# A change to a kernel

A Trainium2 kernel in Tile. Each change is traced through the code before it is run; then its result is given, and at the end why.

## The inputs

From the reference program:

~~~python
D_MODEL = 2048
BATCH = 1
SEQ = 256
DEPTH = 1
DEC_BATCH = 8
DEC_SEQ = 8
PAST_LEN = 2048
PAGE_SIZE = 128
N_HEADS = 4
D_QK = D_MODEL // 2
D_V = D_MODEL
DK_HEAD = D_QK // N_HEADS
DV_HEAD = D_V // N_HEADS
GATE_RANK = 16
GATE_NORMALIZER = 16
CHUNK = 16
D_POOL = D_MODEL // 2
POOL_GROUPS = 4
POOL_WINDOWS = (2, 4, 8, 16)
POOL_BUF = 15
POOL_IN_G = D_POOL // POOL_GROUPS
POOL_OUT_G = D_MODEL // POOL_GROUPS
N_IN = 2 * D_QK + 2 * D_V + D_POOL + 2 * D_MODEL + GATE_RANK
D_FF = ((8 * D_MODEL + 3 * 256 - 1) // (3 * 256)) * 256
EPS = 1e-6
kernel_name = "gla_pool_hybrid_adaln_decode_step"
_drawn_inputs = setup_inputs
def setup_inputs(seed: int = 0) -> dict:
    key = jax.random.key(seed)
    ks = jax.random.split(key, 24)
    f32 = jnp.float32
    nrm = lambda k, s, sc: jax.random.normal(k, s, f32) * sc
    return {
        "x_prompt": nrm(ks[0], (BATCH, SEQ, D_MODEL), 1.0),
        "x_sample": nrm(ks[1], (DEC_BATCH, DEC_SEQ, D_MODEL), 1.0),
        "state_gla": nrm(ks[2], (DEPTH, DEC_BATCH, N_HEADS, DK_HEAD, DV_HEAD), 1.0),
        "state_pool": nrm(ks[3], (DEPTH, DEC_BATCH, POOL_BUF, D_POOL), 1.0),
        "c_prompt": nrm(ks[4], (BATCH, D_MODEL), 1.0),
        "c_sample": nrm(ks[5], (DEC_BATCH, D_MODEL), 1.0),
        "w_ada": nrm(ks[6], (DEPTH, D_MODEL, 6 * D_MODEL), 0.5 * D_MODEL ** -0.5),
        "b_ada": nrm(ks[7], (DEPTH, 6 * D_MODEL), 0.02),
        "norm1_g": 1.0 + nrm(ks[8], (DEPTH, D_MODEL), 0.1),
        "w_in": nrm(ks[9], (DEPTH, D_MODEL, N_IN), D_MODEL ** -0.5),
        "w_a2": nrm(ks[10], (DEPTH, GATE_RANK, D_QK), GATE_RANK ** -0.5),
        "b_a": nrm(ks[11], (DEPTH, D_QK), 0.1),
        "gla_norm_g": 1.0 + nrm(ks[12], (DEPTH, DV_HEAD), 0.1),
        "w_pool": nrm(ks[13], (DEPTH, POOL_GROUPS, POOL_IN_G, POOL_OUT_G), POOL_IN_G ** -0.5),
        "pool_scale": 1.0 + nrm(ks[14], (DEPTH, D_MODEL), 0.1),
        "w_o": nrm(ks[15], (DEPTH, D_MODEL, D_MODEL), D_MODEL ** -0.5),
        "norm2_g": 1.0 + nrm(ks[16], (DEPTH, D_MODEL), 0.1),
        "w_gu": nrm(ks[17], (DEPTH, D_MODEL, 2 * D_FF), D_MODEL ** -0.5),
        "w_down": nrm(ks[18], (DEPTH, D_FF, D_MODEL), D_FF ** -0.5),
        "final_norm_g": 1.0 + nrm(ks[19], (D_MODEL,), 0.1),
    }
def setup_inputs(seed=0):
    import zlib
    import numpy as np
    out = dict(_drawn_inputs(seed))
    spreads = {}
    factors = {'gla_norm_g': 5.246, 'pool_scale': 3.734}
    for name, (base, spread) in spreads.items():
        noise = np.random.default_rng([zlib.crc32(name.encode()), seed]).standard_normal(out[name].shape)
        drawn = base * np.exp(spread * noise) if base else spread * noise
        out[name] = __import__('jax').numpy.asarray(drawn.astype(out[name].dtype))
    for name, factor in factors.items():
        out[name] = (out[name] * factor).astype(out[name].dtype)
    return out
~~~

## The kernel

This version passes the check below. Parts that the changes do not touch are left out, as marked.

~~~python
from contextlib import ExitStack
import numpy as np
import concourse.bacc as _bacc
import concourse.bass as bass
import concourse.tile as tile
from concourse import mybir
from concourse.masks import make_identity
from concourse.bass_utils import run_bass_kernel_spmd
F32 = mybir.dt.float32
F32R = mybir.dt.float32r
I32 = mybir.dt.int32
AF = mybir.ActivationFunctionType
ALU = mybir.AluOpType
AX = mybir.AxisListType
PSUM = bass.MemoryType.PSUM
DRAM = bass.MemoryType.DRAM
P = 128
TP, NB, LS = 256, 8, 8
TS = NB * LS
T = TP + TS
D = 2048
KT = D // P
FF = 5632
FT = FF // P
H, DK, DV = 4, 256, 512
WINDOWS = (2, 4, 8, 16)
PB = 15
EPS = 1e-6
# ... lines 29 to 35 stand in the diff
    m = 32 * (c // 32) + 15
    dq = ((s > m) & (s <= c)).astype(np.float32) - ((s > c) & (s <= m)).astype(np.float32)
    e = np.zeros((P, 4, 4), np.float32)
    for j in range(4):
# ... lines 40 to 43 left out
    after = (s > c).astype(np.float32)
# ... lines 45 to 64 left out
NM0, NM1, NMS = 272, 400, 128
CFW = NM0 + NM1 + NMS + 64
def body(tc, A):
    nc = tc.nc
# ... lines 69 to 76 stand in the diff
    uid = [0]
    def nm(s):
        uid[0] += 1
        return "%s_%d" % (s, uid[0])
    def misc():
        return pmisc.tile([P, 512], F32, tag="m", name=nm("pm"))
    V, S, G, PE = nc.vector, nc.scalar, nc.gpsimd, nc.tensor
# ... lines 84 to 89 left out
    cumr = cp.tile([P, NM0 + NM1 + NMS], F32R, name="cumr")
    M0, M1, MS = cumr[:, 0:NM0], cumr[:, NM0:NM0 + NM1], cumr[:TS, NM0 + NM1:NM0 + NM1 + NMS]
    epst = cp.tile([P, 1], F32, name="epst")
# ... lines 93 to 95 left out
    mod = cp.tile([P, 6 * KT, 9], F32, name="mod")
    scT = cp.tile([P, KT, 32], F32, name="scT")
    bada = cp.tile([P, 6 * KT], F32, name="bada")
    vec = cp.tile([P, 4 * KT + 4], F32, name="vec")
    N1G, N2G, FG, PSC, GNG = vec[:, 0:16], vec[:, 16:32], vec[:, 32:48], vec[:, 48:64], vec[:, 64:68]
    alr = cp.tile([17, T], F32, name="alr")
    def tr(out, in_):
        k = in_.shape[0]
        PE.transpose(out, in_, ident[:k, :k])
    def raw_chunk(src, nk, nn, pool=None, tag="raw", bufs=3):
# ... lines 106 to 119 stand in the diff
        PE.matmul(ps, lhsT=wlo, rhs=xhi, start=False, stop=stop)
    def proj(w, col, k0, k1, xh, xl):
# ... lines 122 to 134 stand in the diff
    wgu = A["w_gu"][0].rearrange("(kt p) n -> p kt n", p=P)
    wdn = A["w_down"][0].rearrange("(kt p) n -> p kt n", p=P)
    def ada(sec, b0, nb=2, pool=None, bufs=2):
        pool = pool or apool[0]
# ... lines 139 to 149 stand in the diff
        for i in range(nb):
            tr(pt[:, i * P:(i + 1) * P], sb[:, i * P:(i + 1) * P])
        dst = mod[:, blk:blk + nb, :]
        V.tensor_reduce(dst, pt[:, 0:w].rearrange("p (b j r) -> p b r j", b=nb, j=4)[:, :, 0:9, :],
                        axis=AX.X, op=ALU.add)
        bb = bada[:, blk:blk + nb].unsqueeze(2).broadcast_to([P, nb, 9])
        V.tensor_tensor(dst, dst, bb, op=ALU.add)
        if sec in (1, 4):
# ... lines 158 to 163 stand in the diff
        return mod[:, sec * KT + kt, 1:9].unsqueeze(2).broadcast_to([P, NB, LS])
    def s3(ap):
        return ap.rearrange("p (b t) -> p b t", t=LS)
    hh = [hp.tile([P, T], F32R, tag="hh%d" % k, name="hh%d" % k) for k in range(KT)]
    hl = [hp.tile([P, T], F32R, tag="hl%d" % k, name="hl%d" % k) for k in range(KT)]
    def hilo(hi, lo, x):
        S.copy(hi, x)
        V.tensor_sub(lo, x, hi.bitcast(F32))
    def affine(x, a, b, kt):
        V.tensor_scalar(x[:, 0:TP], x[:, 0:TP], modp(a, kt), modp(b, kt), op0=ALU.mult, op1=ALU.add)
        V.tensor_tensor(s3(x[:, TP:T]), s3(x[:, TP:T]), mods(a, kt), op=ALU.mult)
        V.tensor_tensor(s3(x[:, TP:T]), s3(x[:, TP:T]), mods(b, kt), op=ALU.add)
    xspill = dp.tile([KT, P, T], F32, name="xspill")
    mix = ExitStack()
    gp = mix.enter_context(tc.tile_pool(name="gp", bufs=1))
# ... lines 179 to 196 left out
        src = ps[:, :, 0:T]
# ... lines 198 to 209 left out
        if acc is not None or kind in "qkv":
            dst = getattr(g, kind)[:, 2 * i:2 * i + 2, :]
        if acc is not None or kind in "qkv":
# ... lines 213 to 221 left out
    def gates(g, kind, i, src):
# ... lines 223 to 226 left out
        sg = gp.tile([P, 2, T], F32, tag="sg", name=nm("sg"))
# ... lines 228 to 232 left out
    def units(h):
        return [("q", 0, OQ + DK * h), ("k", 0, OK_ + DK * h), ("v", 0, OV + DV * h),
                ("v", 1, OV + DV * h + 256), ("u", 0, OU + 256 * h),
                ("og", 0, OOG + DV * h), ("og", 1, OOG + DV * h + 256),
# ... lines 237 to 245 stand in the diff
        x2d = A["x_prompt"][0]
        V.memset(scT, 0.0)
        make_identity(nc, ident)
        pt = misc()
# ... lines 250 to 260 left out
        vr1 = xp.tile([4 * KT + 4, P], F32, name="vr1")
        for j, n in enumerate(("norm1_g", "norm2_g", "final_norm_g", "pool_scale")):
            a = A[n] if n == "final_norm_g" else A[n][0]
# ... lines 264 to 277 stand in the diff
            n = P if i < 2 else TS
            S.activation(junk[:n], xn[i][:n], AF.Square, accum_out=ssq[:n, i:i + 1])
        S.activation(ssq, ssq, AF.Sqrt, scale=1.0 / D, bias=epst)
# ... lines 281 to 283 left out
        for i in range(3):
            n = P if i < 2 else TS
            V.tensor_scalar(dg[:n, i, :n], ident[:n, :n], ssq[:n, i:i + 1], None, op0=ALU.mult)
# ... lines 287 to 317 stand in the diff
                nc.gpsimd.dma_start(msk, A["ci"])
                cum = xp.tile([P, NM0 + NM1 + NMS], F32, name="cum")
# ... lines 320 to 345 stand in the diff
    keP = lp.tile([P, 2, NB, 32], F32, name="keP")
    kdP = lp.tile([P, 2, NB, 32], F32R, name="kdP")
    vTP = lp.tile([P, 4, NB, 32], F32R, name="vTP")
    attT = lp.tile([P, 3, P], F32, name="attT")
    attP = lp.tile([P, 2, P], F32, name="attP")
    G.memset(qeP, 0.0)
    G.memset(keP, 0.0)
# ... lines 353 to 369 stand in the diff
            for s in range(2):
                PE.matmul(pa[:, DK * s:DK * s + DK], lhsT=alr[:, s * P:(s + 1) * P], rhs=wsl, start=True, stop=True)
            PE.matmul(pb[:TS, 0:DK], lhsT=alr[:, TP:T], rhs=wsl, start=True, stop=True)
# ... lines 373 to 387 left out
            for t, l, ps, hi, lo in pieces:
                S.copy(hi, l)
                V.tensor_sub(lo, l, hi.bitcast(F32))
            E["o"] = lp.tile([P, 4, T], F32, tag="EQK", name=nm("EQK"))
# ... lines 392 to 398 stand in the diff
                ds = slice(d * P, (d + 1) * P)
                for ps, rows, s, rhs, a, b in ((pa, P, 0, M0, 0, NM0), (pa, TS, 2, MS, NM0, NM0 + NMS),
                                               (pb, P, 1, M1, 0, NM1)):
                    PE.matmul(ps[:, a:b], lhsT=E["lgh"][:rows, s, ds], rhs=rhs, start=True, stop=False)
                    PE.matmul(ps[:, a:b], lhsT=E["lgl"][:rows, s, ds], rhs=rhs, start=False, stop=True)
                EQ, EK, EX = E["EQ"][:, d], E["EK"][:, d], E["EX"][:, d]
                i16 = 1.0 / 16.0
                for dst, sc in ((EQ, i16), (EK, -i16)):
                    S.activation(dst[:, 0:P], pa[:, 0:P], AF.Exp, scale=sc)
                    S.activation(dst[:, P:2 * P], pb[:, 0:P], AF.Exp, scale=sc)
                    S.activation(dst[:, TP:T], pa[:, NM0:NM0 + TS], AF.Exp, scale=sc)
                S.activation(EX[:, 0:144], pa[:, P:NM0], AF.Exp, scale=i16)
# ... lines 411 to 418 stand in the diff
                V.tensor_tensor(qeP[:, d, :, 0:LS], s3(EQ[:, d, TP:T]), s3(q[:, d, TP:T]), op=ALU.mult)
                kk = s3(k[:, d, TP:T])
                V.tensor_tensor(keP[:, d, :, 0:LS], s3(EK[:, d, TP:T]), kk, op=ALU.mult)
# ... lines 422 to 433 left out
            E["kdA"], E["q2"] = kq[:, 0], kq[:, 1]
            V.tensor_tensor(EX[:, :, 0:P], EX[:, :, 0:P], k[:, :, 0:P], op=ALU.mult)
            V.tensor_tensor(EX[:, :, 144:272], EX[:, :, 144:272], k[:, :, P:TP], op=ALU.mult)
# ... lines 437 to 443 stand in the diff
                v = s3(g.v[:, e, TP:T])
                for c in (0, 2):
# ... lines 446 to 452 stand in the diff
            for n in range(2):
                t = w4([P, 2, 3, 4, 32])
                base = 128 if n == 0 else 400
# ... lines 456 to 470 left out
            pb = misc()
            for d in range(2):
                PE.matmul(pb[:, 0:P], lhsT=E["EX"][:, d, 0:P], rhs=E["q2"][:, d], start=d == 0, stop=d == 1)
# ... lines 474 to 480 stand in the diff
                pt = misc()
                for e in range(4):
# ... lines 483 to 491 stand in the diff
                    tr(pt[:, e * P:(e + 1) * P],
# ... lines 493 to 499 stand in the diff
                tr(pt[:, d * P:(d + 1) * P], E["kdA"][:, d])
# ... lines 501 to 507 stand in the diff
                    tr(pt[:, gg * DK + d * P:gg * DK + (d + 1) * P],
# ... lines 509 to 515 stand in the diff
                for e in (2 * e2, 2 * e2 + 1):
                    po = pt[:, (e % 2) * TP:(e % 2) * TP + TP]
                    PE.matmul(po, lhsT=E["vn"][:, 0, e * P:(e + 1) * P],
                              rhs=attT[:, 0:2].rearrange("p a t -> p (a t)"), start=True, stop=False)
                    PE.matmul(po[:, P:TP], lhsT=E["vn"][:, 1, e * P:(e + 1) * P], rhs=attT[:, 2],
# ... lines 521 to 528 stand in the diff
                for s in range(2):
                    PE.matmul(pt, lhsT=E["kdn"][:, s, d * P:(d + 1) * P], rhs=E["vn"][:, s],
                              start=s == 0, stop=s == 1)
                t = lp.tile([P, DV], F32, tag="sf", name=nm("sf"))
# ... lines 533 to 540 stand in the diff
                for d in range(2):
                    PE.matmul(pt[:, 0:P], lhsT=keP[:, d, 4 * gg:4 * gg + 4, :].rearrange("p b r -> p (b r)"),
# ... lines 543 to 549 stand in the diff
                nc.gpsimd.dma_start(t, A["state_gla"][0, 4 * gg:4 * gg + 4, h, d * P:(d + 1) * P, :]
                                    .rearrange("b p e -> p b e"))
                E["S0", gg, d] = t
            return f
        def s_inter(gg, d):
            def f():
                if d == 0:
                    pt = E["oi"] = misc()
                    PE.matmul(pt, lhsT=attP[:, gg], rhs=E["vp"][:, gg].bitcast(F32), start=True, stop=False,
                              skip_group_check=True)
                pt = E["oi"]
                for j in range(4):
                    PE.matmul(pt[32 * j:32 * j + 32, :], lhsT=qeP[:, d, 4 * gg + j, :], rhs=E["S0", gg, d][:, j],
                              start=False, stop=d == 1, tile_position=(0, 32 * j), skip_group_check=True)
            return f
        def s_oback(gg):
            def f():
                t = lp.tile([P, DV], F32, tag="sf", name=nm("osn"))
                S.copy(t, E["oi"])
                p2 = misc()
                for e in range(4):
                    tr(p2[:, e * P:(e + 1) * P], t[:, e * P:(e + 1) * P])
                src = p2.rearrange("p (e j t) -> p e j t", e=4, t=32)
                for e in range(4):
                    V.tensor_copy(s3(E["o"][:, e, TP + 32 * gg:TP + 32 * gg + 32]), src[:, e, :, 0:LS])
            return f
        def s_state(gg, d, j0):
            def f():
                t = E["S0", gg, d]
                for j in (j0, j0 + 1):
                    pt = misc()
                    PE.matmul(pt, lhsT=E["kpn"][32 * j:32 * j + 32, gg, d * P:(d + 1) * P],
                              rhs=E["vp"][32 * j:32 * j + 32, gg], start=True, stop=True, tile_position=(32 * j, 0))
                    c = 4 * gg + j
                    V.scalar_tensor_tensor(t[:, j], t[:, j], E["dec"][:, d, c:c + 1], pt, op0=ALU.mult, op1=ALU.add)
                if j0 == 2:
# ... lines 586 to 602 stand in the diff
            sq = w4([P, 3, T])
            S.activation(acc, o[:, 0], AF.Square)
            S.activation(sq, o[:, 1:4], AF.Square)
# ... lines 606 to 608 left out
            PE.matmul(pt[:, 0:T], lhsT=ones, rhs=acc, start=True, stop=True)
            rs = acc
            S.activation(rs, pt[:, 0:T], AF.Sqrt, scale=1.0 / DV, bias=epst)
# ... lines 612 to 618 stand in the diff
        E = {}
        st = []
        u = g.u
        def s_sp():
            E["sp"] = lp.tile([NB * PB, 256], F32, tag="sp", name=nm("sp"))
            nc.gpsimd.dma_start(E["sp"], A["state_pool"][0, :, :, 256 * h:256 * h + 256].rearrange("b r c -> (b r) c"))
        st.append(s_sp)
        def s_hist():
            G.memset(u[:, :, 0:PB], 0.0)
            _, us = u_parts(g)
            pt = misc()
            for f in range(2):
                tr(pt[:, f * P:f * P + NB * PB], E["sp"][:, f * P:(f + 1) * P])
            for f in range(2):
                V.tensor_copy(us[:, f, :, 0:PB], pt[:, f * P:f * P + NB * PB].rearrange("p (b r) -> p b r", r=PB))
# ... lines 634 to 640 stand in the diff
            for f in range(2):
                tr(pt[0:TS, f * P:(f + 1) * P], cm[:, f])
                tr(pt[0:PB, 256 + f * P:256 + (f + 1) * P], u[:, f, UEP - PB:UEP])
# ... lines 644 to 650 left out
        def s_win():
# ... lines 652 to 663 left out
            up, us = u_parts(g)
# ... lines 665 to 671 left out
            dh = lp.tile([P, 2, T], F32R, tag="dh", name=nm("dh"))
            dl = lp.tile([P, 2, T], F32R, tag="dl", name=nm("dl"))
            hilo(dh, dl, d)
# ... lines 675 to 689 stand in the diff
                                           op0=ALU.mult, op1=ALU.mult)
        return st, [s_y]
    def merge_step(g, E):
        def f():
            for e in range(4):
                o = E["o"][:, e]
                V.tensor_tensor(o, o, g.og[:, e], op=ALU.mult)
                V.tensor_tensor(g.gb[:, e], o, g.gb[:, e], op=ALU.add)
        return f
    queue = []
    def pump(n):
        for _ in range(min(n, len(queue))):
            queue.pop(0)()
# ... lines 703 to 724 stand in the diff
        for ui, (kind, i, col) in enumerate(units(h)):
            if kind == "og" and i == 0:
                pump(len(queue))
                new_gates(g)
            ps = proj(win, col, 0, KT, hh, hl)
            evac(ps, g, kind, i, None)
            if kind == "u":
                pump(len(queue))
# ... lines 733 to 739 stand in the diff
    mh = [hp.tile([P, T], F32R, tag="hh%d" % k, name="mh%d" % k) for k in range(KT)]
    ml = [hp.tile([P, T], F32R, tag="hl%d" % k, name="ml%d" % k) for k in range(KT)]
    for k in range(KT):
        hilo(mh[k], ml[k], merged[k // 4][:, k % 4])
    mix.close()
    fp = ctx.enter_context(tc.tile_pool(name="fp", bufs=1))
    x1 = [fp.tile([P, T], F32, name="x1_%d" % k) for k in range(KT)]
    for k in range(KT):
        nc.sync.dma_start(x1[k], xspill[k])
    acc = fp.tile([P, T], F32, tag="acc", name="acc1")
    def sq_acc(acc, k, first):
        if first:
            S.activation(acc, x1[k], AF.Square)
        else:
            sq = fp.tile([P, T], F32, tag="sq", bufs=2, name=nm("sq"))
            S.activation(sq, x1[k], AF.Square)
            V.tensor_tensor(acc, acc, sq, op=ALU.add)
    def residual(ps, i, k, sec):
        V.scalar_tensor_tensor(x1[k][:, 0:TP], ps[:, i, 0:TP], modp(sec, k), x1[k][:, 0:TP],
                               op0=ALU.mult, op1=ALU.add)
# ... lines 760 to 775 stand in the diff
        rs = fp.tile([P, T], F32, tag="rs", name=nm("rs"))
# ... lines 777 to 808 stand in the diff
                k = 2 * ui + i
                residual(ps, i, k, 5)
                if pi == 1:
# ... lines 812 to 821 left out
    pt = misc()
# ... lines 823 to 831 left out
    for a in range(3):
        n = P if a < 2 else TS
        for c in range(2):
# ... lines 835 to 839 left out
            dst = A["y_p"][0, a * P:(a + 1) * P] if a < 2 else ys
# ... lines 841 to 847 left out
def kernel(**inputs):
    arrays = {n: np.ascontiguousarray(inputs[n]) for n in INS}
    arrays["cf"], arrays["ci"] = shape_constants()
    nc = _bacc.Bacc("TRN2", target_bir_lowering=False, num_devices=1)
    A = {n: nc.dram_tensor(n, a.shape, mybir.dt.from_np(a.dtype), kind="ExternalInput").ap()
# ... lines 853 to 859 stand in the diff
~~~

## The check

Each version is built for the chip and then run in the instruction-level simulator with its race detector on. The run must end, and the outputs must be finite and agree with the reference within bounds. A version can fail by a data race, a semaphore race, a deadlock, NaN or inf, wrong values, a read of memory that it has not written, or a refusal by the build. The simulator fills memory that was never written with NaN and refuses most reads of bytes that still belong to an earlier tile. Tile gives a tile its slot at its first write; tiles of one tag take their slots in the order in which the code first writes them, while other ready work may be reordered; a deadlock over slots is found when the kernel is built.

## Change 1, to the kernel above

~~~diff
--- before.py
+++ after.py
@@ -29,7 +29,10 @@
 OQ, OK_, OV, OOG, OU, OGA, OGB, OAL = 0, 1024, 2048, 4096, 6144, 7168, 9216, 11264
 UEP = PB + TP
 UEW = UEP + NB * (PB + LS)
-SLICES = ((0, 1), (1, 2), (2, 4), (4, 8), (8, 12), (12, 16))
+PSY = 12
+WB = 5
+AB = 3
+SLICES = ((0, 2), (2, 4), (4, 8), (8, 16))
 def shape_constants():
     s = np.arange(P)[:, None]
     c = np.arange(P)[None, :]
@@ -69,8 +72,10 @@
     ctx = ExitStack()
     cp = ctx.enter_context(tc.tile_pool(name="cp", bufs=1))
     wp = ctx.enter_context(tc.tile_pool(name="wp", bufs=3))
-    hp = ctx.enter_context(tc.tile_pool(name="hp", bufs=1))
+    hcx = ExitStack()
+    hp = hcx.enter_context(tc.tile_pool(name="hp", bufs=1, side="right"))
     acx = ExitStack()
+    acx.callback(lambda: None)
     pmain = ctx.enter_context(tc.tile_pool(name="pmain", bufs=2, space=PSUM))
     pmisc = ctx.enter_context(tc.tile_pool(name="pmisc", bufs=4, space=PSUM))
     dp = ctx.enter_context(tc.tile_pool(name="dp", bufs=1, space=DRAM))
@@ -106,14 +111,21 @@
         t = (pool or wp).tile([P, nk, nn], F32, tag=tag, bufs=bufs, name=nm("raw"))
         nc.sync.dma_start(t, src)
         return t
-    def split(raw, shape):
-        hi = wp.tile(shape, F32R, tag="whi", name=nm("whi"))
-        lo = wp.tile(shape, F32R, tag="wlo", name=nm("wlo"))
+    def split(raw):
+        n = raw.shape[2]
+        hi = wp.tile([P, 512 // n, n], F32R, tag="whi", bufs=WB, name=nm("whi"))
+        lo = wp.tile([P, 512 // n, n], F32R, tag="wlo", bufs=WB, name=nm("wlo"))
+        hi, lo = hi[:, 0:raw.shape[1]], lo[:, 0:raw.shape[1]]
         S.copy(hi, raw)
         V.tensor_sub(lo, raw, hi.bitcast(F32))
         return hi, lo
     def split_chunk(src, nk, nn):
-        return split(raw_chunk(src, nk, nn), [P, nk, nn])
+        raw = raw_chunk(src, nk, nn)
+        step = 512 // nn
+        for k in range(0, nk, step):
+            hi, lo = split(raw[:, k:min(k + step, nk)])
+            for j in range(hi.shape[1]):
+                yield k + j, hi[:, j], lo[:, j]
     def mm3(ps, whi, wlo, xhi, xlo, start, stop):
         PE.matmul(ps, lhsT=whi, rhs=xhi, start=start, stop=False)
         PE.matmul(ps, lhsT=whi, rhs=xlo, start=False, stop=False)
@@ -122,13 +134,33 @@
         ps = pmain.tile([P, 2, 512], F32, tag="pm", name=nm("ps"))
         for c0 in range(k0, k1, 4):
             nk = min(4, k1 - c0)
-            whi, wlo = split_chunk(w[:, c0:c0 + nk, col:col + 256], nk, 256)
-            for j in range(nk):
+            for j, whi, wlo in split_chunk(w[:, c0:c0 + nk, col:col + 256], nk, 256):
                 kt = c0 + j
                 for i in range(2):
-                    mm3(ps[:, i, :T], whi[:, j, i * P:(i + 1) * P], wlo[:, j, i * P:(i + 1) * P],
+                    mm3(ps[:, i, :T], whi[:, i * P:(i + 1) * P], wlo[:, i * P:(i + 1) * P],
                         xh[kt], xl[kt], kt == k0, kt == k1 - 1)
         return ps
+    def projs(wcols, k0, k1, xh, xl):
+        pp = [pmain.tile([P, 2, 512], F32, tag="pm", name=nm("ps")) for _ in wcols]
+        for c0 in range(k0, k1, 4):
+            nk = min(4, k1 - c0)
+            for ps, (w, col) in zip(pp, wcols):
+                for j, whi, wlo in split_chunk(w[:, c0:c0 + nk, col:col + 256], nk, 256):
+                    kt = c0 + j
+                    for i in range(2):
+                        mm3(ps[:, i, :T], whi[:, i * P:(i + 1) * P], wlo[:, i * P:(i + 1) * P],
+                            xh[kt], xl[kt], kt == k0, kt == k1 - 1)
+        return pp
+    def proj2(w, col, k0, k1, xh, xl):
+        pp = [pmain.tile([P, 2, 512], F32, tag="pm", name=nm("ps")) for _ in range(2)]
+        for c0 in range(k0, k1, 2):
+            nk = min(2, k1 - c0)
+            for j, whi, wlo in split_chunk(w[:, c0:c0 + nk, col:col + 512], nk, 512):
+                kt = c0 + j
+                for i in range(4):
+                    mm3(pp[i // 2][:, i % 2, :T], whi[:, i * P:(i + 1) * P], wlo[:, i * P:(i + 1) * P],
+                        xh[kt], xl[kt], kt == k0, kt == k1 - 1)
+        return pp
     wada = A["w_ada"][0].rearrange("(kt p) n -> p kt n", p=P)
     win = A["w_in"][0].rearrange("(kt p) n -> p kt n", p=P)
     wo = A["w_o"][0].rearrange("(kt p) n -> p kt n", p=P)
@@ -139,11 +171,13 @@
         blk = sec * KT + b0
         w = nb * P
         ps = misc()
-        for c in range(4):
-            raw = raw_chunk(wada[:, 4 * c:4 * c + 4, blk * P:(blk + nb) * P], 4, w, pool, "araw", bufs)
-            for j in range(4):
-                PE.matmul(ps[32 * j:32 * j + 32, 0:w], lhsT=scT[:, 4 * c + j, :], rhs=raw[:, j, :],
-                          start=c == 0, stop=c == 3, tile_position=(0, 32 * j))
+        step = 8 // nb
+        for k0 in range(0, KT, step):
+            raw = raw_chunk(wada[:, k0:k0 + step, blk * P:(blk + nb) * P], step, w, pool, "araw", bufs)
+            for i in range(step):
+                j, r = (k0 + i) % 4, (k0 + i) // 4
+                PE.matmul(ps[32 * j:32 * j + 32, 0:w], lhsT=scT[:, k0 + i, :], rhs=raw[:, i, :],
+                          start=r == 0, stop=r == 3, tile_position=(0, 32 * j))
         sb = pool.tile([P, w], F32, tag="adasb", name=nm("adasb"))
         S.copy(sb, ps[:, 0:w])
         pt = misc()
@@ -158,6 +192,55 @@
             g = N1G if sec == 1 else N2G
             V.tensor_scalar(dst, dst, 1.0, None, op0=ALU.add)
             V.tensor_tensor(dst, dst, g[:, b0:b0 + nb].unsqueeze(2).broadcast_to([P, nb, 9]), op=ALU.mult)
+    ada_q = [(s, b) for s in (4, 2, 3, 5) for b in range(0, KT, 4)]
+    ada_raw = {}
+    ada_ps = []
+    def ada_load(c):
+        if c < 8 * len(ada_q) and c not in ada_raw:
+            sec, b = ada_q[c // 8]
+            col = (sec * KT + b) * P
+            ada_raw[c] = raw_chunk(wada[:, 2 * (c % 8):2 * (c % 8) + 2, col:col + 512], 2, 512, apool[0], "araw", AB)
+    def ada_step():
+        n = len(ada_done)
+        sec, b = ada_q[n // 4]
+        r = n % 4
+        ada_done.append(n)
+        for c in range(2 * n, 2 * n + 2):
+            ada_load(c)
+        if r == 0:
+            ada_ps[:] = [misc()]
+        ps = ada_ps[0]
+        for j in range(4):
+            PE.matmul(ps[32 * j:32 * j + 32, :], lhsT=scT[:, 4 * r + j, :], rhs=ada_raw[2 * n + j // 2][:, j % 2, :],
+                      start=r == 0, stop=r == 3, tile_position=(0, 32 * j))
+        for c in range(2 * n + 2, 2 * n + 2 + AB):
+            ada_load(c)
+        if r < 3:
+            return
+        pt = misc()
+        for q in range(2):
+            sb = apool[0].tile([P, 2 * P], F32, tag="adasb", name=nm("adasb"))
+            S.copy(sb, ps[:, 2 * q * P:2 * (q + 1) * P])
+            for i in range(2):
+                tr(pt[:, (2 * q + i) * P:(2 * q + i + 1) * P], sb[:, i * P:(i + 1) * P])
+        blk = sec * KT + b
+        V.tensor_reduce(mod[:, blk:blk + 4, :], pt.rearrange("p (b j r) -> p b r j", b=4, j=4)[:, :, 0:9, :],
+                        axis=AX.X, op=ALU.add)
+        if b == KT - 4:
+            dst = mod[:, sec * KT:(sec + 1) * KT, :]
+            bb = bada[:, sec * KT:(sec + 1) * KT].unsqueeze(2).broadcast_to([P, KT, 9])
+            V.tensor_tensor(dst, dst, bb, op=ALU.add)
+            if sec == 4:
+                V.tensor_scalar(dst, dst, 1.0, None, op0=ALU.add)
+                V.tensor_tensor(dst, dst, N2G.unsqueeze(2).broadcast_to([P, KT, 9]), op=ALU.mult)
+    ada_done = []
+    ada_acc = [0.0]
+    def ada_pump(rate, limit):
+        ada_acc[0] += rate
+        while ada_acc[0] >= 1.0:
+            ada_acc[0] -= 1.0
+            if len(ada_done) < limit:
+                ada_step()
     def modp(sec, kt):
         return mod[:, sec * KT + kt, 0:1]
     def mods(sec, kt):
@@ -237,9 +320,8 @@
                 ("ga", 0, OGA + DV * h), ("ga", 1, OGA + DV * h + 256),
                 ("gb", 0, OGB + DV * h), ("gb", 1, OGB + DV * h + 256)]
     with tc.tile_pool(name="head", bufs=1) as xp:
-        xh = xp.tile([P, KT, T], F32, name="xh")
-        flat = xh.rearrange("p k t -> p (k t)")
-        crow, junk = flat[0:9, 0:D], flat[:, 0:D]
+        junk = xp.tile([P, D], F32, name="junk")
+        crow = junk[0:9, :]
         nc.sync.dma_start(crow[0:1, :], A["c_prompt"])
         nc.sync.dma_start(crow[1:9, :], A["c_sample"])
         xn = [xp.tile([P, D], F32, name="xn%d" % i) for i in range(3)]
@@ -264,14 +346,15 @@
             nc.sync.dma_start(vr1[16 * j:16 * j + 16, :], a.rearrange("(r p) -> r p", p=P))
         nc.sync.dma_start(vr1[64:68, :], A["gla_norm_g"][0].rearrange("(r p) -> r p", p=P))
         def hada(sec, b, nb):
-            ada(sec, b, nb, xp, 5)
+            ada(sec, b, nb, *head_ring)
+        head_ring = [xp, 7]
         pt = misc()
         tr(pt[:, 0:96], vr0)
         tr(pt[:, 96:164], vr1)
         V.tensor_copy(bada, pt[:, 0:96])
         V.tensor_copy(vec, pt[:, 96:164])
-        hada(0, 0, 1)
-        hada(1, 0, 1)
+        hada(0, 0, SLICES[0][1])
+        hada(1, 0, SLICES[0][1])
         ssq = xp.tile([P, 3], F32, name="ssq")
         V.memset(ssq, 1.0)
         for i in range(3):
@@ -287,31 +370,49 @@
             PE.matmul(prs[:, i * P:i * P + n], lhsT=ones[:n, :], rhs=dg[:n, i, :n], start=True, stop=True)
         rx = xp.tile([P, T], F32, name="rx")
         V.tensor_copy(rx, prs[:, 0:T])
-        for k in range(KT):
-            pt = misc()
-            for i in range(3):
-                n = P if i < 2 else TS
-                tr(pt[:, i * P:i * P + n], xn[i][:n, k * P:(k + 1) * P])
-            xT = xp.tile([P, T], F32, tag="xT", bufs=2, name=nm("xT"))
-            S.copy(xT, pt[:, 0:T])
-            nc.gpsimd.dma_start(xspill[k], xT)
-            V.tensor_tensor(xh[:, k, :], pt[:, 0:T], rx, op=ALU.mult)
-        V.memset(alr, 1.0)
         def h_unit(k0, nk):
             for k in range(k0, k0 + nk):
-                affine(xh[:, k, :], 1, 0, k)
-                hilo(hh[k], hl[k], xh[:, k, :])
+                pt = misc()
+                for i in range(3):
+                    n = P if i < 2 else TS
+                    tr(pt[:, i * P:i * P + n], xn[i][:n, k * P:(k + 1) * P])
+                xT = xp.tile([P, T], F32, tag="xT", bufs=2, name=nm("xT"))
+                xh = xp.tile([P, T], F32, tag="xh", bufs=2, name=nm("xh"))
+                S.copy(xT, pt[:, 0:T])
+                V.tensor_tensor(xh, pt[:, 0:T], rx, op=ALU.mult)
+                nc.gpsimd.dma_start(xspill[k], xT)
+                affine(xh, 1, 0, k)
+                hilo(hh[k], hl[k], xh)
+        def alr_proj(walr, cum):
+            V.tensor_copy(cumr, cum)
+            pa = misc()
+            for k0 in range(0, KT, 8):
+                wal = []
+                for tag in ("whi", "wlo"):
+                    t = wp.tile([P, 8, 64], F32R, tag=tag, bufs=WB, name=nm("wal"))
+                    G.memset(t.bitcast(F32), 0.0)
+                    wal.append(t)
+                wk = walr[:, k0:k0 + 8]
+                S.copy(wal[0][:, :, 0:16], wk)
+                V.tensor_sub(wal[1][:, :, 0:16], wk, wal[0][:, :, 0:16].bitcast(F32))
+                for j in range(8):
+                    k = k0 + j
+                    mm3(pa[:64, 0:T], wal[0][:, j], wal[1][:, j], hh[k], hl[k], k == 0, k == KT - 1)
+            G.memset(alr, 1.0)
+            V.tensor_copy(alr[0:16, :], pa[0:16, 0:T])
         g0 = new_group(0)
         new_gates(g0)
         for si, (k0, k1) in enumerate(SLICES):
             if si == 0:
-                h_unit(0, 1)
+                h_unit(0, SLICES[0][1])
             bg = []
             if si + 1 < len(SLICES):
                 n0, n1 = SLICES[si + 1]
                 st_ = min(2, n1 - n0)
                 for b in range(n0, n1, st_):
-                    bg += [lambda b=b: hada(0, b, st_), lambda b=b: hada(1, b, st_), lambda b=b: h_unit(b, st_)]
+                    nb = st_
+                    bg += [lambda b=b, nb=nb: hada(0, b, nb), lambda b=b, nb=nb: hada(1, b, nb),
+                           lambda b=b, nb=nb: h_unit(b, nb)]
             elif si == len(SLICES) - 1:
                 walr = xp.tile([P, KT, 16], F32, name="walr")
                 nc.gpsimd.dma_start(walr, win[:, :, OAL:OAL + 16])
@@ -320,26 +421,20 @@
                 nc.gpsimd.dma_start(cum, A["cf"][:, 64:CFW])
                 nc.gpsimd.dma_start(invc, A["cf"][:, 0:64])
             us = units(0)
+            us = [u for u in us if u[0] in "qku"] + [u for u in us if u[0] not in "qku" and u[1] == 0]
             done = 0
             for ui, (kind, i, col) in enumerate(us):
-                ps = proj(win, col, k0, k1, hh, hl)
-                evac(ps, g0, kind, i, 0 if si == 0 else 1)
+                if kind in "qku":
+                    evac(proj(win, col, k0, k1, hh, hl), g0, kind, 0, 0 if si == 0 else 1)
+                else:
+                    for i, ps in enumerate(proj2(win, col, k0, k1, hh, hl)):
+                        evac(ps, g0, kind, i, 0 if si == 0 else 1)
+                if si == len(SLICES) - 1 and ui == 1:
+                    alr_proj(walr, cum)
                 want = len(bg) * (ui + 1) // len(us)
                 while done < want:
                     bg[done]()
                     done += 1
-            if si == len(SLICES) - 1:
-                walh = wp.tile([P, KT, 64], F32R, tag="whi", name="walh")
-                wall = wp.tile([P, KT, 64], F32R, tag="wlo", name="wall")
-                V.memset(walh.bitcast(F32), 0.0)
-                V.memset(wall.bitcast(F32), 0.0)
-                S.copy(walh[:, :, 0:16], walr)
-                V.tensor_sub(wall[:, :, 0:16], walr, walh[:, :, 0:16].bitcast(F32))
-                V.tensor_copy(cumr, cum)
-                pa = misc()
-                for k in range(KT):
-                    mm3(pa[:64, 0:T], walh[:, k, :], wall[:, k, :], hh[k], hl[k], k == 0, k == KT - 1)
-                V.tensor_copy(alr[0:16, :], pa[0:16, 0:T])
     apool = [acx.enter_context(tc.tile_pool(name="ap", bufs=1, side="right"))]
     lp = mix.enter_context(tc.tile_pool(name="lp", bufs=1))
     qeP = lp.tile([P, 2, NB, 32], F32, name="qeP")
@@ -353,17 +448,16 @@
     G.memset(attT, 0.0)
     G.memset(attP, 0.0)
     def w4(shape, dt=F32):
-        return lp.tile(shape, dt, tag="w4", bufs=5, name=nm("w4"))
+        return lp.tile(shape, dt, tag="w4", bufs=4, name=nm("w4"))
     def gla_steps(g):
         h = g.h
         st = []
         E = {}
         def s_wa2():
-            t = lp.tile([17, DK], F32, tag="wa2", name=nm("wa2"))
+            t = lp.tile([NB * PB, DK], F32, tag="sp", name=nm("wa2"))
             nc.gpsimd.dma_start(t[0:16, :], A["w_a2"][0, :, DK * h:DK * h + DK])
             nc.gpsimd.dma_start(t[16:17, :], A["b_a"][:, DK * h:DK * h + DK])
-            E["wa2"] = t
-        st.append(s_wa2)
+            E["wa2"] = t[0:17]
         def s_gk():
             pa, pb = misc(), misc()
             wsl = E["wa2"]
@@ -392,7 +486,6 @@
             E["EQ"], E["EK"] = E["o"][:, 0:2], E["o"][:, 2:4]
             E["dec"] = lp.tile([P, 2, NB], F32, tag="dec", name=nm("dec"))
             E["EX"] = lp.tile([P, 2, 480], F32, tag="EX", name=nm("EX"))
-        st.append(s_gk)
         def s_exp(d):
             def f():
                 pa, pb = misc(), misc()
@@ -411,8 +504,6 @@
                 S.activation(EX[:, 144:416], pb[:, P:NM1], AF.Exp, scale=i16)
                 S.activation(EX[:, 416:480], pa[:, NM0 + TS:NM0 + 2 * TS], AF.Exp, scale=i16)
             return f
-        st.append(s_exp(0))
-        st.append(s_exp(1))
         def s_prod():
             EQ, EK, EX, q, k = E["EQ"], E["EK"], E["EX"], g.q, g.k
             for d in range(2):
@@ -437,7 +528,6 @@
             V.tensor_tensor(E["q2"], EX[:, :, 272:400], q[:, :, P:TP], op=ALU.mult)
             for d in range(2):
                 V.tensor_scalar(E["kdA"][:, d], EX[:, d, 0:P], EX[:, d, 399:400], None, op0=ALU.mult)
-        st.append(s_prod)
         def s_vstack():
             for e in range(4):
                 v4 = vTP[:, e].rearrange("p b (c t) -> p b c t", t=LS)
@@ -446,7 +536,6 @@
                     S.copy(v4[:, :, c, :], v)
                 for c in (1, 3):
                     V.tensor_tensor(v4[:, :, c, :], v, v4[:, :, 0, :].bitcast(F32), op=ALU.subtract)
-        st.append(s_vstack)
         def s_att():
             pa = misc()
             qj = []
@@ -474,7 +563,6 @@
             for n in range(2):
                 V.copy_predicated(attT[:, 2 * n], msk[:, 0:P], pa[:, 2 * n * P:2 * n * P + P])
             S.copy(attT[:, 1], pb[:, 0:P])
-        st.append(s_att)
         def s_nat():
             vn = w4([P, 2, DV])
             for s in range(2):
@@ -483,9 +571,8 @@
                     tr(pt[:, e * P:(e + 1) * P], g.v[:, e, s * P:(s + 1) * P])
                 S.copy(vn[:, s], pt)
             E["vn"] = vn
-        st.append(s_nat)
         def s_nat2():
-            vp = w4([P, 2, DV], F32R)
+            vp = lp.tile([P, 2, DV], F32R, tag="vp", name=nm("vp"))
             for gg in range(2):
                 pt = misc()
                 for e in range(4):
@@ -493,7 +580,6 @@
                        vTP[:, e, 4 * gg:4 * gg + 4, :].rearrange("p b r -> p (b r)").bitcast(F32))
                 S.copy(vp[:, gg], pt)
             E["vp"] = vp
-        st.append(s_nat2)
         def s_nat3():
             pt = misc()
             for d in range(2):
@@ -501,7 +587,7 @@
                 tr(pt[:, DK + d * P:DK + (d + 1) * P], E["EX"][:, d, 144:272])
             kdn = w4([P, 2, DK])
             V.tensor_copy(kdn, pt.rearrange("p (s d) -> p s d", s=2))
-            kpn = w4([P, 2, DK], F32R)
+            kpn = lp.tile([P, 2, DK], F32R, tag="kpn", name=nm("kpn"))
             pt = misc()
             for gg in range(2):
                 for d in range(2):
@@ -509,7 +595,6 @@
                        kdP[:, d, 4 * gg:4 * gg + 4, :].rearrange("p b r -> p (b r)").bitcast(F32))
             S.copy(kpn, pt.rearrange("p (s d) -> p s d", s=2))
             E["kdn"], E["kpn"] = kdn, kpn
-        st.append(s_nat3)
         def s_o(e2):
             def f():
                 pt = misc()
@@ -521,8 +606,6 @@
                               start=False, stop=True)
                 S.copy(E["o"][:, 2 * e2:2 * e2 + 2, 0:TP], pt.rearrange("p (e t) -> p e t", e=2))
             return f
-        st.append(s_o(0))
-        st.append(s_o(1))
         def s_sfin(d):
             def f():
                 pt = misc()
@@ -533,8 +616,6 @@
                 S.copy(t, pt)
                 nc.gpsimd.dma_start(A["o_gp"][0, 0, h, d * P:(d + 1) * P, :], t)
             return f
-        st.append(s_sfin(0))
-        st.append(s_sfin(1))
         def s_attP():
             for gg in range(2):
                 pt = misc()
@@ -543,7 +624,6 @@
                               rhs=qeP[:, d, 4 * gg:4 * gg + 4, :].rearrange("p b r -> p (b r)"),
                               start=d == 0, stop=d == 1)
                 V.copy_predicated(attP[:, gg], msk[:, P:2 * P], pt[:, 0:P])
-        st.append(s_attP)
         def s_load(gg, d):
             def f():
                 t = lp.tile([P, 4, DV], F32, tag="S0", bufs=2, name=nm("S0"))
@@ -586,17 +666,6 @@
                     nc.gpsimd.dma_start(A["o_gs"][0, 4 * gg:4 * gg + 4, h, d * P:(d + 1) * P, :]
                                         .rearrange("b p e -> p b e"), t)
             return f
-        st.insert(0, s_load(0, 0))
-        st.insert(1, s_load(0, 1))
-        for gg in range(2):
-            for d in range(2):
-                st.append(s_inter(gg, d))
-                if d == 1:
-                    st.append(s_oback(gg))
-                st.append(s_state(gg, d, 0))
-                st.append(s_state(gg, d, 2))
-                if gg == 0:
-                    st.append(s_load(1, d))
         def s_norm():
             o = E["o"]
             acc = lp.tile([P, T], F32, tag="acc", name=nm("acc"))
@@ -612,7 +681,14 @@
             V.reciprocal(rs, rs)
             for e in range(4):
                 V.scalar_tensor_tensor(o[:, e], o[:, e], GNG[:, e:e + 1], rs, op0=ALU.mult, op1=ALU.mult)
-        st.append(s_norm)
+        st += [s_load(0, 0), s_load(0, 1), s_wa2, s_gk, s_exp(0), s_exp(1), s_prod, s_vstack, s_nat2, s_nat3, s_attP,
+               s_inter(0, 0), s_inter(0, 1), s_oback(0)]
+        for d in range(2):
+            st += [s_state(0, d, 0), s_state(0, d, 2), s_load(1, d)]
+        st += [s_att, s_nat, s_o(0), s_o(1), s_sfin(0), s_sfin(1), s_inter(1, 0), s_inter(1, 1), s_oback(1)]
+        for d in range(2):
+            st += [s_state(1, d, 0), s_state(1, d, 2)]
+        st += [s_norm]
         return st, E
     def pool_steps(g):
         h = g.h
@@ -634,7 +710,7 @@
         st.append(s_hist)
         def s_buf():
             _, us = u_parts(g)
-            cm = lp.tile([P, 2, TS], F32, tag="cm", name=nm("cm"))
+            cm = lp.tile([P, 2, TS], F32, tag="acc", name=nm("cm"))
             for f in range(2):
                 G.tensor_copy(s3(cm[:, f]), us[:, f, :, PB:])
             pt = misc()
@@ -675,15 +751,12 @@
             E["dh"], E["dl"] = dh, dl
         st.append(s_win)
         def s_y():
-            whi, wlo = split_chunk(A["w_pool"][0, h].rearrange("(k p) n -> p k n", p=P), 2, 512)
-            for i in range(2):
-                ps = pmain.tile([P, 2, 512], F32, tag="pm", name=nm("psy"))
-                for e in range(2):
-                    c = (2 * i + e) * P
-                    for k in range(2):
-                        mm3(ps[:, e, :T], whi[:, k, c:c + P], wlo[:, k, c:c + P], E["dh"][:, k], E["dl"][:, k],
-                            k == 0, k == 1)
-                E.setdefault("ps", []).append(ps)
+            pp = [pmain.tile([P, 2, 512], F32, tag="pm", name=nm("psy")) for _ in range(2)]
+            for k, whi, wlo in split_chunk(A["w_pool"][0, h].rearrange("(k p) n -> p k n", p=P), 2, 512):
+                for e in range(4):
+                    mm3(pp[e // 2][:, e % 2, :T], whi[:, e * P:(e + 1) * P], wlo[:, e * P:(e + 1) * P],
+                        E["dh"][:, k], E["dl"][:, k], k == 0, k == 1)
+            for i, ps in enumerate(pp):
                 for e in range(2):
                     ee = 2 * i + e
                     V.scalar_tensor_tensor(g.gb[:, ee], ps[:, e, 0:T], PSC[:, 4 * h + ee:4 * h + ee + 1], g.gb[:, ee],
@@ -703,22 +776,14 @@
     for r in range(4):
         pass
     nc.gpsimd.dma_start(A["o_ps"][0, :, 0:PB - LS, :], A["state_pool"][0, :, LS:PB, :])
-    ada_left = [(s, b) for s in (2, 3, 4, 5) for b in range(0, KT, 2)]
-    n_units = 33 + 6
-    cnt = [0]
-    def ada_pump():
-        cnt[0] += 1
-        want = 32 * cnt[0] // n_units
-        while 32 - len(ada_left) < want:
-            ada(*ada_left.pop(0))
     st, E = gla_steps(g0)
     pst, psy = pool_steps(g0)
     def sig0():
         for kind in ("og", "ga", "gb"):
             for i in range(2):
                 gates(g0, kind, i, getattr(g0, kind)[:, 2 * i:2 * i + 2, :])
-    queue += [sig0] + pst + psy + st + [merge_step(g0, E)]
-    RATE = 7
+    queue += [sig0] + pst + st[:PSY] + psy + st[PSY:] + [merge_step(g0, E)]
+    RATE = 10
     for h in range(1, H):
         pump(RATE)
         g = new_group(h)
@@ -733,7 +798,7 @@
                 st, E = gla_steps(g)
                 pst, psy = pool_steps(g)
                 queue += pst + st
-            ada_pump()
+            ada_pump(1.1, 48)
             pump(RATE)
         queue += psy + [merge_step(g, E)]
     pump(len(queue))
@@ -760,16 +825,22 @@
         t = fp.tile([P, TS], F32, tag="rt", bufs=2, name=nm("rt"))
         V.tensor_tensor(s3(t), s3(ps[:, i, TP:T]), mods(sec, k), op=ALU.mult)
         V.tensor_tensor(x1[k][:, TP:T], x1[k][:, TP:T], t, op=ALU.add)
+    xs = fp.tile([P, KT, TS], F32, name="xs")
+    tiny = fp.tile([P, 1], F32, name="tiny")
     for ui in range(8):
         ps = proj(wo, 256 * ui, 0, KT, mh, ml)
-        if ui == 6:
-            while ada_left:
-                ada(*ada_left.pop(0))
+        if ui == 5:
+            while len(ada_done) < 48:
+                ada_step()
         for i in range(2):
             residual(ps, i, 2 * ui + i, 2)
-            sq_acc(acc, 2 * ui + i, ui == 0 and i == 0)
-        if ui < 6:
-            ada_pump()
+            k = 2 * ui + i
+            sq_acc(acc, k, k == 0)
+            G.tensor_tensor(s3(xs[:, k]), s3(x1[k][:, TP:T]), mods(4, k), op=ALU.mult)
+        if ui < 5:
+            ada_pump(1.6, 48)
+        if ui == 6:
+            S.activation(tiny, epst, AF.Sqrt)
     def rstd_bcast(acc):
         pt = misc()
         PE.matmul(pt[:, 0:T], lhsT=ones, rhs=acc, start=True, stop=True)
@@ -777,32 +848,46 @@
         S.activation(rs, pt[:, 0:T], AF.Sqrt, scale=1.0 / D, bias=epst)
         V.reciprocal(rs, rs)
         return rs
-    acx.close()
     f2 = ctx.enter_context(tc.tile_pool(name="f2", bufs=1))
     rs = rstd_bcast(acc)
     h2h = [hp.tile([P, T], F32R, tag="hh%d" % k, name="h2h%d" % k) for k in range(KT)]
     h2l = [hp.tile([P, T], F32R, tag="hl%d" % k, name="h2l%d" % k) for k in range(KT)]
     for k in range(KT):
         t = f2.tile([P, T], F32, tag="h2", bufs=3, name=nm("h2"))
-        V.tensor_tensor(t, x1[k], rs, op=ALU.mult)
-        affine(t, 4, 3, k)
-        hilo(h2h[k], h2l[k], t)
+        V.scalar_tensor_tensor(t[:, 0:TP], x1[k][:, 0:TP], modp(4, k), rs[:, 0:TP], op0=ALU.mult, op1=ALU.mult)
+        G.tensor_tensor(t[:, TP:T], xs[:, k], rs[:, TP:T], op=ALU.mult)
+        G.tensor_tensor(s3(t[:, TP:T]), s3(t[:, TP:T]), mods(3, k), op=ALU.add)
+        S.activation(h2h[k][:, 0:TP], t[:, 0:TP], AF.Identity, bias=modp(3, k))
+        S.copy(h2h[k][:, TP:T], t[:, TP:T])
+        V.scalar_tensor_tensor(h2l[k][:, 0:TP], t[:, 0:TP], modp(3, k), h2h[k][:, 0:TP].bitcast(F32),
+                               op0=ALU.add, op1=ALU.subtract)
+        V.tensor_sub(h2l[k][:, TP:T], t[:, TP:T], h2h[k][:, TP:T].bitcast(F32))
     acc2 = fp.tile([P, T], F32, tag="acc", name="acc2")
-    yn = [f2.tile([P, D], F32, name="yn%d" % i) for i in range(3)]
-    parts = ((0, 24), (24, 44))
+    parts = ((0, 22), (22, 44))
     for pi, (f0, f1) in enumerate(parts):
         ah, al = {}, {}
         for f in range(f0, f1, 2):
-            pg = proj(wgu, f * P, 0, KT, h2h, h2l)
             sg = f2.tile([P, 2, T], F32, tag="sg", name=nm("sg"))
-            S.activation(sg, pg[:, :, 0:T], AF.Silu)
-            pu = proj(wgu, FF + f * P, 0, KT, h2h, h2l)
+            if f == 0:
+                pg, pu = projs(((wgu, f * P), (wgu, FF + f * P)), 0, KT, h2h, h2l)
+                S.activation(sg, pg[:, :, 0:T], AF.Silu)
+            else:
+                pg = proj(wgu, f * P, 0, KT, h2h, h2l)
+                S.activation(sg, pg[:, :, 0:T], AF.Silu)
+                pu = proj(wgu, FF + f * P, 0, KT, h2h, h2l)
             V.tensor_tensor(sg, pu[:, :, 0:T], sg, op=ALU.mult)
             th = f2.tile([P, 2, T], F32R, tag="ah%d" % ((f - f0) // 2), name=nm("ah"))
             tl = f2.tile([P, 2, T], F32R, tag="al%d" % ((f - f0) // 2), name=nm("al"))
             hilo(th, tl, sg)
             for j in range(2):
                 ah[f + j], al[f + j] = th[:, j], tl[:, j]
+            ada_pump(2.0, 64)
+        if pi == 0:
+            acx.close()
+        else:
+            hcx.close()
+            yp = ctx.enter_context(tc.tile_pool(name="yp", bufs=1, side="right"))
+            yn = [yp.tile([P, D], F32, name="yn%d" % i) for i in range(3)]
         for ui in range(8):
             ps = proj(wdn, 256 * ui, f0, f1, ah, al)
             for i in range(2):
@@ -853,7 +938,7 @@
          for n, a in arrays.items()}
     for n, s in OUTS:
         A[n] = nc.dram_tensor(n, s, F32, kind="ExternalOutput").ap()
-    with tile.TileContext(nc) as tc:
+    with tile.TileContext(nc, schedule_with_timeline_sim=True) as tc:
         body(tc, A)
     r = run_bass_kernel_spmd(nc, [arrays], core_ids=[0]).results[0]
     return tuple(r[n] for n, _ in OUTS)
~~~

### Trace

1. The diff in order.
 - Constants: SLICES becomes four slices; PSY=12, WB=5, AB=3.
 - Pools: `hp` moves to the right side under `hcx`.
 - `split`: tags `whi`/`wlo` hold 512 floats in 5 slots, and `split_chunk` becomes a generator. `projs` and `proj2` open two `pm` tiles.
 - `ada`: the chunk loop is redone. `ada_step` is new and `ada_pump` rewritten, with an open misc tile, `araw` x3 and `adasb`.
 - Head: `junk` replaces part of `xh`; `h_unit` transposes per k; `alr_proj` moves into the last slice.
 - `gla_steps`: `w4` goes 5 to 4, `vp`/`kpn` get own tags, `wa2` shares `sp`, and the steps are reordered. `cm` shares `acc`. `s_y` opens two `pm` tiles.
 - Tail: `xs`, `tiny`, h2 on three engines, parts (0,22),(22,44), `acx`/`hcx` closed later, `yn` in `yp`, and a scheduler flag.

2. `split`: n=256 gives [P,2,256] and n=512 gives [P,1,512], both 2 KiB. `raw[:, k:min(k + step, nk)]` with nk=4, n=256 gives k=0 and 2; yields are 0,1,2,3. With (k0,k1)=(0,2) nk is 2, one split. Each pair is consumed before the next, so five slots rotate freely. `wal` [P,8,64] is also 2 KiB. The indices agree with `kt = c0 + j`.

3. `proj2`: i=0..3 go to `pp[i // 2][:, i % 2, :T]`, four separate banks, 320 fp32 each. Start comes at kt==k0 and stop at k1-1. Two open groups never share a bank, so one start clears no other group's bits. Can two `pm` tiles at once starve? pmain has two slots and every earlier tile is evacuated by code emitted before, so both come free. `s_y` runs only from `pump`, after an evac. PSUM is 2x2 + 4 = 8 banks.

4. `ada`, nb=2: step=4, k0=0,4,8,12; `j, r = (k0 + i) % 4, (k0 + i) // 4` gives j=i, r=0..3. This is the former arithmetic. Slices 0-2, 2-4, 4-8, 8-16 cover all 16 blocks of sections 0 and 1.

5. `ada_step`, n=0: loads 0,1, uses `ada_raw[2*n + j//2]` = 0,0,1,1 with k-tiles 0..3, then loads 2,3,4. With three slots, load 3 needs tile 0's release and load 4 needs tile 1's; their matmuls are already emitted. At n=1, loads 2 and 3 exist and 5,6 follow. At n=63 chunks 126,127 are used and `c < 8 * len(ada_q)` = 128 stops the rest. Each quadrant sees r=0 start and r=3 stop over 512 columns, one bank.

6. Can the misc tile kept from r=0 to r=3 starve the other steps? About four units pass, with `pump(10)` between. Slots come from a free pool, so a long-held tile costs one of four. The worst printed overlap is `ada_ps`, its final `pt` and `E["oi"]`, three; `s_oback` with `oi`, `p2` and `ada_ps` is also three; `s_gk` and `s_exp` take two beside it. Four suffice, although the omitted part of `s_att` cannot be counted beyond `pa` and `pb`.

7. Who finishes `mod` before each read? The order is sections 4,2,3,5, sixteen steps each, with bias at `b == KT - 4`. Heads 1..3 give 33 units at 1.1, 36 steps: sections 4 and 2 (32) are complete before `residual(..., 2)` and `mods(4, k)`. In wo, ui 0..4 add 8, giving 44; at ui 5 the while reaches 48, so section 3 is complete before h2. In part 0, eleven trips at 2.0 offer 22 against the 16 needed, reaching 64 before `acx.close()` and before `residual(..., 5)`. In part 1 `len(ada_done) < 64` is false, so no closed pool is written.

8. The pool stack: right holds hp, then ap; ap closes first, then hp, then `yp` opens. On the left, gp/lp close with `mix` before fp and f2. hp closes after the last `proj(wgu...)` is emitted, and the new `yn` bytes wait on tile releases. FFN space in KiB: wp 32, hp 40, ap 13, fp about 29.5, f2 about 63.75, cp roughly 13: about 191 of 208. The mix phase cannot be totalled; its printed changes nearly cancel (ap +4, wp -4, w4 -4, vp/kpn +6, wa2/cm -1.5). The head loses about 1.5 net besides wp's saving.

9. Head: `us` becomes q,k,u, then v,og,ga,gb with i==0, four 512-wide units. Is column order kept? `units` puts the second half at +256, so i=0,1 of `pp` match. `alr_proj` runs at ui==1 of the last slice; all `h_unit` calls were emitted by the end of slice 2, since `want` reaches `len(bg)`. `walr` and `cum` are loaded just before. `G.memset(alr, 1.0)` precedes the copy into rows 0..15, and row 16 stays one. GpSimd's operands are all SBUF.

10. GLA order: `E["o"]` shares bytes with `EQ`/`EK`, and `s_oback(0)` now comes before `s_att`. Does it overwrite a factor still needed? It writes columns `TP + 32 * gg` on; the sample factors are consumed in `s_prod` into `qeP`, `keP`. `s_att` builds the prompt's `attT`; its omitted lines are not visible, but the printed sample factor reads are all earlier. `s_o` writes 0:TP only after `s_att`. On the printed lines the columns are disjoint.

11. `w4` with four slots: before, vn, vp, kdn, kpn all drew on the ring. Now at `s_att` kq (if it is a w4 tile; its line is omitted) and kdn are held, plus two `t`: four. `vn` comes after q2's last reader. This is exactly full; a further w4 tile in the omitted lines would need checking, and none is printed.

12. Shared tags: `sp` is read in `s_hist` before `s_wa2` in queue order, and both are 256 wide. `cm` ends in `s_buf`, before `acc` in `s_norm`. `vp`, `kpn` last serve `s_state(1,1,2)`, before the next head. For S0, `s_load(1,d)` follows both `s_state(0,d,*)`. PSY=12 puts `s_y` between `s_inter(0,0)` and `(0,1)`, in other banks, after `s_win` and `sig0`.

13. h2: t = x1*g*rs on the prompt, `Identity` adds the bias, and `h2l` is (t+b) - h2h. For samples `xs*rs + b`, with `xs` taken after that k's residual. The algebra equals the old form; operands start at partition 0. `tiny` reads the written `epst`. `projs` at f==0 finishes both groups before Silu.

14. Forecast: nothing found breaks. The riskiest access is `s_oback(0)` writing into the EQ/EK tile ahead of `s_att`; `E["o"][:, e, TP + 32 * gg:...]` confines it to sample columns already consumed by `s_prod`. Remaining doubt lies in the exactly full `w4` ring, mix-phase space and the scheduler flag. A pass is expected.

Verdict before the run: it passes the check (chance of passing: 80 in 100).

### Result

The version passed the check.

## Why change 1 passed

A near version read memory that it had not written, or went out of bounds:

~~~text
RuntimeError: Attempt to read data for sbuf tensor alr_84 (id: 15) accessed memory that's partially uninitialized
~~~

From that version to this one (the hunks that bear on the fault; 14 others are left out):

~~~diff
--- before.py
+++ after.py
@@ -370,14 +385,19 @@
                 hilo(hh[k], hl[k], xh)
         def alr_proj(walr, cum):
-            walh = wp.tile([P, KT, 64], F32R, tag="whi", name="walh")
-            wall = wp.tile([P, KT, 64], F32R, tag="wlo", name="wall")
-            G.memset(walh.bitcast(F32), 0.0)
-            G.memset(wall.bitcast(F32), 0.0)
-            S.copy(walh[:, :, 0:16], walr)
-            V.tensor_sub(wall[:, :, 0:16], walr, walh[:, :, 0:16].bitcast(F32))
             V.tensor_copy(cumr, cum)
             pa = misc()
-            for k in range(KT):
-                mm3(pa[:64, 0:T], walh[:, k, :], wall[:, k, :], hh[k], hl[k], k == 0, k == KT - 1)
+            for k0 in range(0, KT, 8):
+                wal = []
+                for tag in ("whi", "wlo"):
+                    t = wp.tile([P, 8, 64], F32R, tag=tag, bufs=WB, name=nm("wal"))
+                    G.memset(t.bitcast(F32), 0.0)
+                    wal.append(t)
+                wk = walr[:, k0:k0 + 8]
+                S.copy(wal[0][:, :, 0:16], wk)
+                V.tensor_sub(wal[1][:, :, 0:16], wk, wal[0][:, :, 0:16].bitcast(F32))
+                for j in range(8):
+                    k = k0 + j
+                    mm3(pa[:64, 0:T], wal[0][:, j], wal[1][:, j], hh[k], hl[k], k == 0, k == KT - 1)
+            G.memset(alr, 1.0)
             V.tensor_copy(alr[0:16, :], pa[0:16, 0:T])
         g0 = new_group(0)
~~~

The change removes the head's `V.memset(alr, 1.0)`, so something else must write the last row of `alr`. The tile is `[17, T]`, and `V.tensor_copy(alr[0:16, :], pa[0:16, 0:T])` writes only rows 0 to 15. Row 16 must hold ones: `s_gk` uses `alr[:, s * P:(s + 1) * P]` and `alr[:, TP:T]` over all 17 rows against `wa2`, whose row 16 is loaded from `b_a`.

This version keeps it right with `G.memset(alr, 1.0)` inside `alr_proj`, placed ahead of the copy. Tile tracks the overlapping writes and orders the copy after the memset, so rows 0 to 15 end as the projection and row 16 as ones.

The near version's `alr_proj` zeroes `walh` and `wall` but has no memset of `alr`; of the differing lines printed, only `G.memset(alr, 1.0)` writes row 16. Its message names `alr_84` as "partially uninitialized", which fits sixteen of seventeen rows written. The reader is likely a matmul in `s_gk`; the message does not name it. The deciding rule, that most reads of never-written bytes are refused, comes from the check and the message. On a chip row 16 would hold whatever was there before, scaling the gate bias (not run).

The trace in hindsight. The forecast was right. Step 9 decided it: "`G.memset(alr, 1.0)` precedes the copy into rows 0..15, and row 16 stays one" names the line that the near version lacks. Recounted, no step that the verdict rests on is false. Step 1 misdescribes two moves: the `alr` projection already ran in the last slice, after its units, and now runs among them; and `hp`, formerly held by `ctx`, now closes earlier through `hcx`, not later. Step 14 instead ranked `s_oback(0)` writing into the EQ/EK tile as riskiest; the near run broke at `alr`. The pass settles the open doubts under the check: the full `w4` ring of step 11, the mix-phase space of step 8, the misc count of step 6 and the scheduler flag. Step 6 (the rest of `s_att`), step 10 (what `s_att` reads) and step 11 (whether `kq` is a `w4` tile) rested on left-out lines; step 8's `cp` size was an estimate.

To carry over. When a change removes or moves a whole-tile memset, list the rows that the remaining writes cover and compare them with the rows every reader takes, above all a constant row used to carry a bias through a matmul.
